# A change to a kernel

A Trainium2 kernel in raw Bass. Each change is traced through the code before it is run; then its result is given, and at the end why.

## The inputs

From the reference program:

~~~python
D_MODEL = 1024
BATCH = 1
SEQ = 512
DEPTH = 1
HEAD_DIM = 64
MIX_WIDTH = D_MODEL
ATTN_WIDTH = MIX_WIDTH // 2
ATTN_Q_HEADS = ATTN_WIDTH // HEAD_DIM
ATTN_KV_HEADS = 2
KV_WIDTH = ATTN_KV_HEADS * HEAD_DIM
WINDOW = 128
ATTN_BLOCK = 128
RWKV_WIDTH = MIX_WIDTH // 4
RWKV_HEADS = RWKV_WIDTH // HEAD_DIM
DECAY_LORA = 64
ICLR_LORA = 64
RWKV_LN_EPS = 64e-5
GLA_VAL_WIDTH = MIX_WIDTH // 4
GLA_HEADS = 4
GLA_VAL_DIM = GLA_VAL_WIDTH // GLA_HEADS
GLA_KEY_WIDTH = GLA_VAL_WIDTH // 2
GLA_KEY_DIM = GLA_KEY_WIDTH // GLA_HEADS
GLA_GATE_LORA = 16
GLA_GATE_NORMALIZER = 16.0
GLA_CHUNK = 64
IN_SPLITS = (ATTN_WIDTH, KV_WIDTH, KV_WIDTH, ATTN_WIDTH,
             3 * RWKV_WIDTH, RWKV_WIDTH,
             GLA_KEY_WIDTH, GLA_KEY_WIDTH, GLA_VAL_WIDTH, GLA_VAL_WIDTH)
IN_WIDTH = 2 * ATTN_WIDTH + 2 * KV_WIDTH + 4 * RWKV_WIDTH + 2 * GLA_KEY_WIDTH + 2 * GLA_VAL_WIDTH
NORM_EPS = 1e-6
DEPTH_2 = 2
N_META = 16
BLOCK_Q = 128
ROPE_THETA = 10000.0
RMS_EPS = 1e-6
def setup_inputs(seed=0):
    out = dict(first_inputs(seed))
    for name, value in second_inputs(seed + 1).items():
        if name != "x":
            out[name + "_2"] = value
    return out
def setup_inputs(seed=0):
    import zlib
    import numpy as np
    out = dict(_drawn_inputs(seed))
    spreads = {}
    factors = {'attn_sinks': 4.357,
     'rwkv_mu_w': 8.0,
     'rwkv_a0': 4.001,
     'rwkv_k_k': 5.165,
     'rwkv_k_a': 2.887,
     'rwkv_ln_w': 3.394,
     'rwkv_ln_b': 4.687,
     'gla_gk_b': 3.448,
     'gla_norm_w': 3.373,
     'da_lambda_q1_2': 8.0,
     'da_subln_2': 3.265,
     'dsa_norm_2': 4.327,
     'dsa_idx_k_norm_2': 5.623,
     'ffn_norm_2': 2.877,
     'ffn_conv_b_2': 2.923}
    for name, (base, spread) in spreads.items():
        noise = np.random.default_rng([zlib.crc32(name.encode()), seed]).standard_normal(out[name].shape)
        drawn = base * np.exp(spread * noise) if base else spread * noise
        out[name] = __import__('jax').numpy.asarray(drawn.astype(out[name].dtype))
    for name, factor in factors.items():
        out[name] = (out[name] * factor).astype(out[name].dtype)
    return out
~~~

## The kernel

This version passes the check below. Parts that the changes do not touch are left out, as marked.

~~~python
import math
from contextlib import ExitStack
import numpy as np
from concourse import mybir
P = 128
D = 1024
KT = D // P
T1 = 512
META = 16
T2 = T1 + META
HALF = T2 // 2
FFN = 2816
# ... lines 13 to 33 left out
N_OUT = 8
N_DA = 24
N_DSA = 31
N_UP = 2 * FT
N_DOWN = 3 * KT
S_IN1 = N_ADA
S_OUT1 = S_IN1 + N_IN1
S_DA = S_OUT1 + N_OUT
S_DAO = S_DA + N_DA
S_UP0 = S_DAO + N_OUT
S_DOWN0 = S_UP0 + N_UP
S_DSA = S_DOWN0 + N_DOWN
S_DSAO = S_DSA + N_DSA
# ... lines 47 to 49 left out
def build(nc, ins, out_t):
# ... lines 51 to 55 left out
    AX = mybir.AxisListType
    ctx = ExitStack()
    def sb(name, shape, dt=F32):
        return ctx.enter_context(nc.sbuf_tensor(name, shape, dt))
    def sem(name):
        return ctx.enter_context(nc.semaphore(name))
    class Steps:
        def __init__(self, eng, counter):
            self.eng, self.counter, self.n = eng, counter, 0
        def did(self, ins):
            ins.then_inc(self.counter, 1)
            self.n += 1
            return ins
        def settle(self):
            self.eng.wait_ge(self.counter, self.n)
        def link(self, ins):
            self.did(ins)
            self.settle()
    psum = ctx.enter_context(nc.psum_tensor("banks", [P, 8, 512], F32))
    h = sb("h", [P, KT, T2])
    cols = sb("cols", [P, NCOL])
    ident = sb("ident", [P, P])
    ones = sb("ones", [P, P])
    identb = sb("identb", [P, P], BF16)
    causalb = sb("causalb", [P, P], BF16)
# ... lines 81 to 83 left out
    stat = sb("stat", [P, 4, 8])
    stat2 = sb("stat2", [P, 8])
    nlam = stat2[:, 4:5]
# ... lines 87 to 90 left out
    first = ExitStack()
# ... lines 92 to 98 left out
    class Carve:
        def __init__(self, base, size):
            self.base, self.size, self.at = base, size, 0
        def take(self, *dims):
            n = int(np.prod(dims))
            v = self.base[:, self.at:self.at + n]
            self.at += n
            assert self.at <= self.size, (self.at, self.size)
            names = "abcd"[:len(dims)]
            if len(dims) == 1:
                return v
            return v.rearrange("p (" + " ".join(names) + ") -> p " + " ".join(names), **dict(zip(names[:-1], dims[:-1])))
# ... lines 111 to 135 left out
    p1 = c1.take(2, 2, 256)
# ... lines 137 to 198 left out
    ARENA2 = 29376
# ... lines 200 to 202 left out
    hn_hi = sb("hn_hi", [P, KT, T2], F32R)
    hn_lo = sb("hn_lo", [P, KT, T2], F32R)
    sq = sb("sq", [P, 2, T2])
    second = ExitStack()
    arena2 = second.enter_context(nc.sbuf_tensor("arena2", [P, ARENA2], F32))
    cb = Carve(arena2, ARENA2)
# ... lines 209 to 220 stand in the diff
    sel = prob_flat[:, 4:8, :]
    assert cb.at <= ARENA2 - 8 * 2 * T2 - 5 * 1024
# ... lines 223 to 236 stand in the diff
    heads_out.enter_context(nc.sbuf_tensor("ahead_of_o_lo", [P, 2 * T2], F32))
    o_lo = heads_out.enter_context(nc.sbuf_tensor("o_lo", [P, KT, T2], F32R))
    heads_out.enter_context(nc.sbuf_tensor("ahead_of_o_hi", [P, ARENA2 - 8 * 2 * T2 - 10 * T2], F32))
# ... lines 240 to 242 left out
    third.enter_context(nc.sbuf_tensor("tables_again", [P, 2 * T2], F32))
# ... lines 244 to 246 left out
    u_c = third.enter_context(nc.sbuf_tensor("u_c", [P, 4, T2], F32))
# ... lines 248 to 255 stand in the diff
    raw_loaded = [sem(f"raw_loaded{r}") for r in range(RAW)]
    names = """r_sums r_pointwise r_inputs r_norm_pe r_norm_dve r_norm_act slot_used params_in x_in consts_in meta_in out_stored dve_step act_step
# ... lines 258 to 268 left out
    scattered = [sem(f"scattered{i}") for i in range(2)]
    S = {n: sem(n) for n in names}
# ... lines 271 to 275 left out
    def halves(v):
        return v.rearrange("p (a b) -> p a b", a=2)
# ... lines 278 to 302 left out
    TILES = [(n, min(P, T2 - n * P)) for n in range(5)]
# ... lines 304 to 306 left out
    LA_PE, LA_DVE, LA_ACT = 3, 2, 2
    def keys(n):
        return min((n + 1) * P, T2)
    def banks_of(b, n):
        if n < 4:
            return psum[:, b, 0:keys(n)]
# ... lines 313 to 324 stand in the diff
    def turned(j):
# ... lines 326 to 328 left out
    UNITS = [(hd, n, w) for hd in range(8) for n, w in TILES]
    HEAD_UNITS = [(hd, n, w) for hd in range(16) for n, w in TILES]
    def sc_sb(v, n):
# ... lines 332 to 343 stand in the diff
        if k == 0:
            return square_sum(v)
        return prob1(1 + k % 2) if v == 2 else sq[:, k % 2, :]
    def tensor_block2(pe):
        mm = nc.tensor.matmul
# ... lines 349 to 358 stand in the diff
            return ins_
        def norm_sum(v):
            pe.wait_ge(S["sq_used"], (KT - 1) * (v - 1))
            for a in range(2):
                last = mm(psum[:, 6 + a, 0:HALF], ones[:, :], square_sum(v)[:, a * HALF:(a + 1) * HALF], start=True, stop=True)
            last.then_inc(S["norm_sum"], 1)
        def project(s0, groups, v, free, after=None):
# ... lines 366 to 377 left out
        def v_transpose(j, base):
            pe.wait_ge(S["v_ch"], base + j + 1)
            if j >= 1:
                pe.wait_ge(S["v_tok"], base + j)
            for n, w in TILES:
                dst = psum[:, 6, n * P:(n + 1) * P] if n < 4 else psum[0:16, 7, 0:P]
                last = nc.tensor.transpose(dst, vch[:, j % 2, n * P:n * P + w], ident[:, :])
            last.then_inc(S["v_tr"], 1)
        def dsa_attention():
# ... lines 387 to 398 left out
            def transposes(u):
# ... lines 400 to 402 left out
                for j in range(n + 1):
                    kj = TILES[j][1]
                    last = nc.tensor.transpose(psum[0:kj, 6, j * w:(j + 1) * w], prob1(u % 4)[0:w, j * P:j * P + kj], ident[0:w, 0:w])
                last.then_inc(S["a_tr"], 1)
            def values(u):
                hd, n, w = HEAD_UNITS[u]
                pe.wait_ge(S["a_pt"], 40 + u + 1)
                pe.wait_ge(S["a_o"], 16 + u)
                e = hd // 2 * P
                for j in range(n + 1):
                    kj = TILES[j][1]
                    last = mm(psum[:, 7, 0:w], vtok[0:kj, j, e:e + P], pt[0:kj, u % 2, j * w:(j + 1) * w], start=j == 0, stop=j == n)
                last.then_inc(S["a_pv"], 1)
            for u in range(LA_PE):
                scores(u)
            for u in range(80):
                if u + LA_PE < 80:
                    scores(u + LA_PE)
                transposes(u)
# ... lines 422 to 465 stand in the diff
            last.then_inc(S["hd_tr"], 1)
        def last_rows():
            for j in range(8):
# ... lines 469 to 498 stand in the diff
                    pe.wait_ge(S["o_split"], j)
# ... lines 500 to 518 left out
        def ffn(i, v, s_up, s_down, base):
            def free(g):
                if g < 3:
                    residual_read(g, base - 8)
                else:
                    pe.wait_ge(S["u_evac"], N_UP * i + g - 2)
            project(s_up, range(N_UP), v, free)
            n = s_down
            for g in range(KT):
# ... lines 528 to 531 left out
                for part in range(3):
# ... lines 533 to 537 left out
                    last.then_inc(S["slot_used"], 1)
                    n += 1
# ... lines 540 to 564 stand in the diff
            if g < 3:
                residual_read(g, 8)
# ... lines 567 to 579 stand in the diff
        pe.wait_ge(S["ki_sq"], 1)
# ... lines 581 to 593 left out
        for i, (n, hd) in enumerate([(n, hd) for n in range(1, 5) for hd in range(8)]):
# ... lines 595 to 622 left out
    def pool_block2(pool):
        g = nc.gpsimd
        def weight_rest(n):
            pool.wait_ge(S["w_hi_done"], n - S_DA + 1)
            w = (n - S_DA) % SPLIT
            g.tensor_tensor(w_lo[:, w, :], raw[:, (n - S_DA) % RAW, :], w_hi[:, w, :].bitcast(F32), ALU.subtract).then_inc(S["w_split_p"], 1)
        def output_rests(base):
# ... lines 630 to 639 stand in the diff
        if n >= N_SLOTS:
            return
        act.wait_ge(S["slot_used"], max(S_DA, n - SPLIT + 1))
# ... lines 643 to 645 left out
    def act_block2(act):
        A = nc.scalar.activation
        st = Steps(act, S["act_step"])
        st.n = 1
# ... lines 650 to 653 left out
        def ahead(n):
            weight_high(act, n + SPLIT)
# ... lines 656 to 661 left out
        def norm_root(v):
            act.wait_ge(S["norm_var"], v + 1)
            A(rs[:, :], rs[:, :], ACT.Sqrt).then_inc(S["norm_std"], 1)
# ... lines 665 to 670 left out
        def scatter(i, p, dst):
            act.wait_ge(S["rope_done"], i + 1)
            for r in range(4):
                m = 4 * p + r
# ... lines 675 to 704 stand in the diff
                    act.wait_ge(S["hd_sum"], hd)
                A(osq, otok[:, :, hd * P:(hd + 1) * P], ACT.Square).then_inc(S["hd_sq"], 1)
            def root(batch, a, b):
                act.wait_ge(S["hd_var"], batch + 1)
# ... lines 709 to 723 stand in the diff
                    root(0, 0, 6)
# ... lines 725 to 730 left out
        def dsa_attention():
            def exps(u):
                hd, n, w = HEAD_UNITS[u]
                act.wait_ge(S["a_max"], 40 + u + 1)
                p = sc_sb(prob1(u % 4), n)
                A(p, p, ACT.Exp, bias=stat[0:w, u % 4, 1:2], accum_out=stat[0:w, u % 4, 2:3]).then_inc(S["a_exp"], 1)
            def out(u):
# ... lines 738 to 741 left out
                if u % 10 == 9:
                    act.wait_ge(S["a_o"], 16 + u + 1)
                    A(o_hi[:, u // 10, :], oT[:, u // 10, :], ACT.Copy).then_inc(S["o_hi"], 1)
            for u in range(LA_ACT):
                exps(u)
            for u in range(80):
# ... lines 748 to 754 stand in the diff
        def ffn(i, v, s_up):
            def product_high(m):
                act.wait_ge(S["prod_done"], FT * i + m + 1)
                A(a_hi[:, m, :], u_c[:, (2 * m + 1) % 4, :], ACT.Copy).then_inc(S["a_hi_done"], 1)
# ... lines 759 to 772 left out
        def to_q(m):
            return qz[:, m // 2, m % 2, :]
        def to_plain_q(m):
# ... lines 776 to 791 stand in the diff
        act.dma_start(sinT, ins["sinT"]).then_inc(S["rope_in"], 16)
# ... lines 793 to 809 left out
        for i, (n, hd) in enumerate([(n, hd) for n in range(1, 5) for hd in range(8)]):
# ... lines 811 to 828 left out
    def vector_block2(ve, st):
        V = nc.vector
        def weight_low(n):
            if n >= N_SLOTS:
                return
            ve.wait_ge(S["w_hi_done"], n - S_DA + 1)
            w = (n - S_DA) % SPLIT
            V.tensor_tensor(w_lo[:, w, :], raw[:, (n - S_DA) % RAW, :], w_hi[:, w, :].bitcast(F32), ALU.subtract).then_inc(S["w_split_d"], 1)
# ... lines 837 to 846 left out
        def norm_scale(v, between=None):
            ve.wait_ge(S["norm_sum"], v + 1)
            V.tensor_scalar(halves(rs[:, :]), psum[:, 6:8, 0:HALF], 1.0 / D, EPS, ALU.mult, ALU.add).then_inc(S["norm_var"], 1)
# ... lines 850 to 852 left out
            st.link(V.reciprocal(rs[:, :], rs[:, :]))
# ... lines 854 to 862 stand in the diff
            if lows and g:
                weight_low(s0 + g + 2)
            ve.wait_ge(S["slot_used"], s0 + g + 2)
            if i >= 2:
                ve.wait_ge(scattered[i % 2], 128 * (i // 2))
            a, b = pair(g), pair(g + 1)
            V.tensor_tensor(halves(rope_t(i, 0)), a, cos2, ALU.mult)
            V.tensor_tensor(halves(rope_t(i, 1)), b, sin2, ALU.mult)
            V.tensor_tensor(halves(rope_t(i, 2)), a, sin2, ALU.mult)
# ... lines 872 to 878 stand in the diff
            def to_tokens(j):
                ve.wait_ge(S["v_tr"], base + j + 1)
                V.tensor_copy(vtok[:, 0:4, j * P:(j + 1) * P], psum[:, 6, :].rearrange("p (n m) -> p n m", n=4))
                V.tensor_copy(vtok[0:16, 4, j * P:(j + 1) * P], psum[0:16, 7, 0:P]).then_inc(S["v_tok"], 1)
            for j in range(8):
                ve.wait_ge(S["slot_used"], s0 + g0 + j + 1)
                V.tensor_tensor(halves(vch[:, j % 2, :]), pair(g0 + j), rs2, ALU.mult).then_inc(S["v_ch"], 1)
# ... lines 886 to 894 left out
        def output_low(j, base, gain=None):
            ve.wait_ge(S["o_hi"], base + j + 1)
            low_half(o_lo[:, j, 0:4 * P], turned(j), o_hi[:, j, 0:4 * P], gain).then_inc(S["o_split"], 1)
# ... lines 898 to 921 stand in the diff
                if half:
                    V.tensor_copy(otok[0:16, 4, hd * P:(hd + 1) * P], out_bank(4))
                V.tensor_copy(otok[:, n:n + 2, hd * P:(hd + 1) * P], psum[:, 7, n * P:(n + 2) * P].rearrange("p (n m) -> p n m", n=2)).then_inc(S["a_o"], 1)
# ... lines 925 to 927 left out
            def variance(a, b):
                ve.wait_ge(S["hd_sum"], b)
                r = slice(5 * a, 5 * b)
                first = esum[:, 10 * a:10 * b:2]
                st.link(V.scalar_tensor_tensor(out=oeps[:, r], in0=first, scalar=EPS, in1=first, op0=ALU.mult, op1=ALU.mult))
                V.scalar_tensor_tensor(out=oroot[:, r], in0=osum[:, r], scalar=1.0 / P, in1=oeps[:, r], op0=ALU.mult, op1=ALU.add).then_inc(S["hd_var"], 1)
            def inverse(batch, a, b):
                ve.wait_ge(S["hd_std"], batch + 1)
                st.link(V.reciprocal(oroot[:, 5 * a:5 * b], oroot[:, 5 * a:5 * b]))
            def scale(hd):
# ... lines 938 to 956 stand in the diff
                    outputs(hd, 0)
                if hd and n == 3:
# ... lines 959 to 964 stand in the diff
            square_sums(7)
# ... lines 966 to 972 left out
        def dsa_attention():
            def soft(u):
                hd, n, w = HEAD_UNITS[u]
                s = stat[0:w, u % 4, :]
                ve.wait_ge(S["a_sc"], 40 + u + 1)
                if u >= 4:
                    ve.wait_ge(S["a_tr"], 40 + u - 3)
                bias = sc_sb(sel[:, n - 1, :], n) if n else causalf[:, :]
                st.link(V.tensor_tensor_reduce(out=sc_sb(prob1(u % 4), n), in0=banks_of(n, n), in1=bias, scale=0.125, scalar=-BIG,
                                               op0=ALU.add, op1=ALU.max, accum_out=s[:, 0:1]))
                V.tensor_scalar(s[:, 1:2], s[:, 0:1], -1.0, None, ALU.mult).then_inc(S["a_max"], 1)
# ... lines 984 to 990 stand in the diff
            for u in range(LA_DVE):
# ... lines 992 to 1052 left out
        st.did(V.tensor_scalar(stat2[:, 4:5], stat2[:, 4:5], -LAMBDA_INIT, None, ALU.add))
        st.link(V.tensor_scalar(stat2[:, 5:6], col("subln"), 1.0 - LAMBDA_INIT, None, ALU.mult))
# ... lines 1055 to 1066 stand in the diff
        norm_scale(4, S_DSA + 2)
# ... lines 1068 to 1078 left out
        st.link(V.scalar_tensor_tensor(out=halves(rope_t(1, 0)), in0=psum[:, 6:8, 0:HALF], scalar=1.0 / 256, in1=halves(rope_t(1, 1)),
                                       op0=ALU.mult, op1=ALU.mult))
# ... lines 1081 to 1104 left out
        for i, (n, hd) in enumerate([(n, hd) for n in range(1, 5) for hd in range(8)]):
# ... lines 1106 to 1159 left out
        for dst, name in ((bones, "bones"), (causalf[:, :], "causalf"), (rmask[:, :], "rmask"),
                          (lvlmask[:, :, :], "lvlmask"), (glamask[:, :, :], "glamask"), (diagmask[:, :], "diagmask"), (gblock[:, :], "gblock"),
                          (reset64[:, :], "reset64"), (reset128[:, :], "reset128")):
# ... lines 1163 to 1181 left out
    def _(pe):
        mm = nc.tensor.matmul
        def slot(n):
            pe.wait_ge(w_loaded[n % RING], 16 * (n // RING + 1))
            return ring[:, n % RING, :].rearrange("p (k m) -> p k m", k=KT)
# ... lines 1187 to 1502 left out
    def _(act):
        A = nc.scalar.activation
        st = Steps(act, S["act_step"])
# ... lines 1506 to 1512 left out
        def take(item):
            if item < 8 and item != 0:
                act.wait_ge(S["slot_used"], S_IN1 + item + 1)
            elif item == 0:
                act.wait_ge(S["lora_done"], 1)
            elif item < 13:
                act.wait_ge(S["lora_done"], 2 + item - 8)
            else:
                act.wait_ge(S["slot_used"], S_IN1 + item - 5 + 1)
            return in_bank(item)
        def evac(dst, item, func=ACT.Copy, part=slice(0, P), **kw):
# ... lines 1524 to 1544 left out
        evac(gz, 12, ACT.Identity, bias=col("gk_b")).then_inc(done, 1)
# ... lines 1546 to 1569 left out
        LATE = ([(zb[:, j, 1:T1 + 1], 1.0) for j in range(6)] + [(gq, 32.0 ** -0.5), (gk, 1.0)] + [(gv[:, j, :], 1.0) for j in range(2)]
# ... lines 1571 to 1658 left out
    def _(ve):
        V = nc.vector
        st = Steps(ve, S["dve_step"])
# ... lines 1662 to 1681 left out
        st.link(V.scalar_tensor_tensor(out=small[:, 8:16], in0=ada[:, 8:16], scalar=1.0, in1=col("norm_pre", 0, 8), op0=ALU.add, op1=ALU.mult))
# ... lines 1683 to 1687 left out
            V.tensor_scalar(h1[:, k, 1:T1 + 1], h1[:, k, 1:T1 + 1], ada[:, k:k + 1], None, ALU.add).then_inc(S["hn_ready"], 1)
# ... lines 1689 to 1707 left out
        V.scalar_tensor_tensor(out=norm_tmp[:, 0:T1], in0=gz, scalar=-1.0, in1=gz, op0=ALU.mult, op1=ALU.min).then_inc(S["g_absz"], 1)
        ve.wait_ge(S["g_ln"], 1)
        st.link(V.scalar_tensor_tensor(out=gz, in0=gz, scalar=0.0, in1=norm_tmp[:, 0:T1], op0=ALU.min, op1=ALU.subtract))
# ... lines 1711 to 1774 left out
        def g_take(lv):
            if lv == 0:
                ve.wait_ge(S["g_zero"], 1)
            for hd in range(0, 4, 2):
                ve.wait_ge(S["g_score"], 4 * lv + hd + 2)
                if lv < 7:
                    at = g_at[:, hd:hd + 2, :].rearrange("p h (n a w) -> p h n a w", a=2, w=1 << lv)[:, :, :, 1, :]
# ... lines 1782 to 1919 left out
def _groups(w):
    k, m = w.shape
    return w.reshape(k // P, P, m // P, P).transpose(2, 1, 0, 3).reshape(m // P, P, k)
# ... lines 1923 to 1931 left out
def _rope_split(w, heads):
    k = w.shape[0]
    return w.reshape(k, heads // 4, 4, 2, 32).transpose(0, 1, 3, 2, 4).reshape(k, heads * 64)
def _vec(v):
    return v.reshape(-1, P).T
def _layout(a):
# ... lines 1938 to 1940 left out
    cut = np.cumsum([512, 128, 128, 512, 768, 256, 128, 128, 256, 256])
# ... lines 1942 to 1950 left out
    qkv = one["da_w_qkv_2"]
# ... lines 1952 to 1963 stand in the diff
        _groups(_pad_cols(wi, P)),
# ... lines 1965 to 2002 left out
def _constants():
# ... lines 2004 to 2029 left out
    return {
# ... lines 2031 to 2035 left out
        "cosT": np.tile(np.cos(ang).T, (4, 1)).astype(f32), "sinT": np.tile(np.sin(ang).T, (4, 1)).astype(f32),
    }
def kernel(**inputs):
# ... lines 2039 to 2042 left out
    ins = {k[3:]: nc.dram_tensor(k, v.shape, mybir.dt.from_np(v.dtype), kind="ExternalInput").ap() for k, v in arrays.items()}
# ... lines 2044 to 2048 left out
~~~

## The check

Each version is built for the chip and then run in the instruction-level simulator with its race detector on. The run must end, and the outputs must be finite and agree with the reference within bounds. A version can fail by a data race, a semaphore race, a deadlock, NaN or inf, wrong values, a read of memory that it has not written, or a refusal by the build. The simulator fills memory that was never written with NaN and refuses most reads of bytes that still belong to an earlier tile.

## Change 1, to the kernel above

~~~diff
--- before.py
+++ after.py
@@ -209,12 +209,12 @@
     cosT = cb.take(T2)
     sinT = cb.take(T2)
     kz = cb.take(8, T2)
-    rope_at = cb.at
     rope_buf = cb.take(2, 4, T2)
     oT = rope_buf.rearrange("p a b t -> p (a b) t")
     vch = cb.take(2, T2)
     wch = vch[:, 0, :]
     pt = cb.take(2, 4 * P)
+    prob_at = cb.at
     prob_buf = cb.take(4, 2, T2)
     prob_flat = prob_buf.rearrange("p a b t -> p (a b) t")
     ki2 = prob_flat[:, 3, :]
@@ -223,14 +223,23 @@
     cb.at = ARENA2 - 8 * 2 * T2 - 5 * 1024
     vtok = cb.take(5, 1024)
     qz = cb.take(8, 2, T2)
-    qs = qz.rearrange("p a b t -> p (a b) t")[:, 0:8, :]
-    otok = arena2[:, rope_at:rope_at + 5 * D].rearrange("p (n m) -> p n m", n=5)
-    cd = Carve(arena2[:, ARENA2 - 8 * T2:ARENA2], 8 * T2)
-    esum = cd.take(80)
-    osum = cd.take(40)
-    oroot = cd.take(40)
-    oeps = cd.take(40)
-    osq = cd.take(5, P)
+    da = Carve(arena2, ARENA2)
+    da.at = prob_at
+    otok = da.take(5, D)
+    vhead = da.take(4, D)
+    da.at = ARENA2 - 8 * 2 * T2
+    qs = da.take(8, T2)
+    prob_pair = da.take(2, 2, T2)
+    esum = da.take(80)
+    osum = da.take(40)
+    oroot = da.take(40)
+    oeps = da.take(40)
+    osq = da.take(5, P)
+    vlast = da.take(D)
+    elast = da.take(8)
+    rlast = da.take(8)
+    clast = da.take(1)
+    prob_four = rope_buf.rearrange("p a (c b) t -> p (a c) b t", c=2)
     qiz = vtok.rearrange("p a b -> p (a b)")[:, 0:8 * T2].rearrange("p (a b t) -> p a b t", a=4, b=2)
     second.close()
     heads_out = ExitStack()
@@ -248,8 +257,8 @@
     third.close()
     def rope_t(i, j):
         return rope_buf[:, i % 2, j, :]
-    def prob(u, c):
-        return prob_buf[:, u % 4, c, :]
+    def prob(u):
+        return prob_pair[:, u % 2] if u <= 30 else prob_four[:, u % 4]
     def prob1(j):
         return prob_flat[:, j, :]
     w_loaded = [sem(f"w_loaded{r}") for r in range(RING)]
@@ -313,12 +322,13 @@
         return psum[0:16, b:b + 2, 0:HALF]
     def idx_bank(i, n):
         return banks_of(2 * (i % 3), n)
-    def sc_bank(n, c):
-        return banks_of(2 * (n % 3) + c if n < 4 else 2 + 2 * c, n)
-    def sc_banks(n):
-        if n < 4:
-            return psum[:, 2 * (n % 3):2 * (n % 3) + 2, 0:keys(n)]
-        return psum[0:16, 2:6, 0:HALF].rearrange("p (c a) t -> p c a t", c=2)
+    def sc_at(u):
+        return 4 if u <= 30 else 2 * ((u - 31) % 3)
+    def da_slots(g):
+        return 2 * (g % 2)
+    def da_pair(g):
+        return psum[:, da_slots(g):da_slots(g) + 2, 0:HALF]
+    STEP_AT = (6, 10, 14, 19, 23, 28, 32, 36, 41, 45)
     def out_bank(n, c=0, width=P):
         at = n % 4 * P + c * width
         return psum[0:TILES[n][1], 7, at:at + width]
@@ -332,12 +342,13 @@
         return v[:, 0:keys(n)] if n < 4 else halves(v[0:16, :])
     def hn_base(v):
         return KT * (v - 1)
-    POOL_SLOTS = range(S_DSA + 7, S_DSAO + 2)
+    POOL_DA = range(S_DA + 3, S_DAO + 2)
+    POOL_DSA = range(S_DSA + 7, S_DSAO + 2)
     def split_of(n):
-        if n in POOL_SLOTS:
-            return S["w_split_p"], n - POOL_SLOTS.start + 1
-        earlier = n - S_DA + 1
-        return S["w_split_d"], earlier if n < POOL_SLOTS.start else earlier - len(POOL_SLOTS)
+        on_pool = len(range(POOL_DA.start, min(n + 1, POOL_DA.stop))) + len(range(POOL_DSA.start, min(n + 1, POOL_DSA.stop)))
+        if n in POOL_DA or n in POOL_DSA:
+            return S["w_split_p"], on_pool
+        return S["w_split_d"], n - S_DA + 1 - on_pool
     def square_sum(v):
         return prob1(0) if v == 2 else u_c[:, 0, :]
     def square(v, k):
@@ -349,10 +360,10 @@
         def slot(n):
             pe.wait_ge(*split_of(n))
             return [w[:, (n - S_DA) % SPLIT, :].rearrange("p (k m) -> p k m", k=KT) for w in (w_hi, w_lo)]
-        def both(g, w, x, j, k, first, last):
+        def both(g, w, x, j, k, first, last, at=None):
             for a in range(2):
                 t = slice(a * HALF, (a + 1) * HALF)
-                o = psum[:, 2 * (g % 3) + a, 0:HALF]
+                o = psum[:, (2 * (g % 3) if at is None else at) + a, 0:HALF]
                 mm(o, w[0][:, j, :], x[0][:, k, t], start=first, stop=False)
                 mm(o, w[0][:, j, :], x[1][:, k, t], start=False, stop=False)
                 ins_ = mm(o, w[1][:, j, :], x[0][:, k, t], start=False, stop=last)
@@ -422,44 +433,99 @@
                 if u:
                     values(u - 1)
             values(79)
-        def pair_scores(u, masked, free):
+        def da_scores(u):
             hd, n, w = UNITS[u]
-            if hd:
-                free(u - (2, 2, 3, 3, 2)[n])
-            elif n >= 3:
-                free(u - (0, 0, 0, 3, 2)[n])
-            for a in range(1 if n < 4 else 2):
+            if u <= 30:
+                pe.wait_ge(S["a_exp"], u)
+            elif u < 34:
+                pe.wait_ge(S["v_tok"], 8)
+                pe.wait_ge(S["a_exp"], 31)
+            else:
+                pe.wait_ge(S["a_exp"], u - 2)
+            if n == 0 and hd % 2 == 0:
+                for b in range(2):
+                    pe.wait_ge(scattered[b], 128 * (hd // 2 + 1))
+            b = sc_at(u)
+            if n < 4:
                 for c in range(2):
                     r = slice(64 * c, 64 * c + 64)
-                    q = qs[r, hd, n * P:n * P + w]
-                    o = sc_bank(n, c)
-                    if n < 4:
-                        last = mm(o, q, kz[r, hd, 0:keys(n)], start=True, stop=not masked)
-                    else:
-                        last = mm(o[:, a, :], q, kz[r, hd, a * HALF:(a + 1) * HALF], start=True, stop=not (masked and a))
-            if masked:
+                    mm(psum[:, b + c, 0:keys(n)], qs[r, hd, n * P:n * P + w], kz[r, hd, 0:keys(n)], start=True, stop=False)
                 for c in range(2):
-                    o = sc_bank(n, c)
-                    if n < 4:
-                        last = mm(o[:, n * P:(n + 1) * P], identb[:, :], causalb[:, :], start=False, stop=True)
-                    else:
-                        last = mm(o[:, 1, 4 * P - HALF:HALF], identb[:, 0:16], causalb[:, 0:16], start=False, stop=True)
+                    last = mm(psum[:, b + c, n * P:(n + 1) * P], identb[:, :], causalb[:, :], start=False, stop=True)
+            else:
+                for a in range(2):
+                    for c in range(2):
+                        r = slice(64 * c, 64 * c + 64)
+                        mm(psum[32 * c:32 * c + 16, b + a, 0:HALF], qs[r, hd, n * P:n * P + w], kz[r, hd, a * HALF:(a + 1) * HALF], start=True, stop=a == 0)
+                for c in range(2):
+                    last = mm(psum[32 * c:32 * c + 16, b + 1, 4 * P - HALF:HALF], identb[:, 0:16], causalb[:, 0:16], start=False, stop=True)
             last.then_inc(S["a_sc"], 1)
-        def prob_transposes(t, u, c):
+        def da_turn(u):
             hd, n, w = UNITS[u]
-            if t:
-                pe.wait_ge(S["a_pt"], t)
+            w = w if n < 4 else 48
+            pe.wait_ge(S["a_prob"], u + 1)
+            if u:
+                pe.wait_ge(S["a_pt"], u)
             for j in range(n + 1):
                 kj = TILES[j][1]
-                last = nc.tensor.transpose(psum[0:kj, 6, j * w:(j + 1) * w], prob(u, c)[0:w, j * P:j * P + kj], ident[0:w, 0:w])
+                last = nc.tensor.transpose(psum[0:kj, 6, j * w:(j + 1) * w], prob(u)[0:w, 0, j * P:j * P + kj], ident[0:w, 0:w])
             last.then_inc(S["a_tr"], 1)
-        def prob_values(t, u, c, e, width):
+        def da_values(u):
             hd, n, w = UNITS[u]
-            pe.wait_ge(S["a_pt"], t + 1)
+            if n == 0:
+                pe.wait_ge(S["v_tok"], hd + 1)
+            if hd or n > 1:
+                pe.wait_ge(S["a_o"], 2 * hd + (n > 1))
+            pe.wait_ge(S["a_pt"], u + 1)
             for j in range(n + 1):
                 kj = TILES[j][1]
-                last = mm(out_bank(n, c, width), pt[0:kj, t % 2, j * w:(j + 1) * w], vtok[0:kj, j, e:e + width], start=j == 0, stop=j == n)
+                v = (vhead[:, j] if j < 4 else vlast)[0:kj, hd * P:(hd + 1) * P]
+                if n < 4:
+                    last = mm(out_bank(n), pt[0:kj, u % 2, j * w:(j + 1) * w], v, start=j == 0, stop=j == n)
+                else:
+                    mm(out_bank(n), pt[0:kj, u % 2, j * 48:j * 48 + 16], v, start=j == 0, stop=False)
+                    last = mm(out_bank(n), pt[0:kj, u % 2, j * 48 + 32:j * 48 + 48], v, start=False, stop=j == n)
             last.then_inc(S["a_pv"], 1)
+        def da_step(u):
+            da_turn(u)
+            da_scores(u + 1)
+            if u:
+                da_values(u - 1)
+        def da_v_transpose(j):
+            pe.wait_ge(S["v_ch"], j + 1)
+            at = da_slots(6 * (j // 2) + 4 + j % 2)
+            for n, w in TILES:
+                dst = psum[:, at, n * P:(n + 1) * P] if n < 4 else psum[0:16, at + 1, 0:P]
+                last = nc.tensor.transpose(dst, vch[:, j % 2, n * P:n * P + w], ident[:, :])
+            last.then_inc(S["v_tr"], 1)
+        def da_free(g):
+            group, r = divmod(g - 2, 6)
+            if g >= 2 and r < 4:
+                pe.wait_ge(S["rope_read"], 4 * group + r + 1)
+            elif g >= 2:
+                pe.wait_ge(S["v_tok"], 2 * group + r - 3)
+        def da_project():
+            for g in range(N_DA):
+                group, r = divmod(g, 6)
+                w = slot(S_DA + g)
+                da_free(g)
+                for k in range(KT):
+                    if g == 0:
+                        pe.wait_ge(S["hn_ready"], hn_base(2) + k + 1)
+                    last = both(g, w, (hn_hi, hn_lo), k, k, k == 0, k == KT - 1, at=da_slots(g))
+                    if k == KT - 1:
+                        last.then_inc(S["slot_used"], 1)
+                    if k == 3 and r == 5:
+                        da_v_transpose(2 * group)
+                    if k == 3 and r == 0 and group:
+                        da_v_transpose(2 * group - 1)
+                    if g == 6 and k == 4:
+                        da_scores(0)
+                    if group and 8 * r + k in STEP_AT:
+                        da_step(10 * (group - 1) + STEP_AT.index(8 * r + k))
+                if g == 0:
+                    norm_sum(2)
+            da_v_transpose(7)
         def output_transposes(j):
             for n in range(4):
                 last = nc.tensor.transpose(turned(j)[:, n * P:(n + 1) * P], otok[:, n, j * P:(j + 1) * P], ident[:, :])
@@ -469,30 +535,24 @@
                 last = nc.tensor.transpose(turned_last(j), otok[0:16, 4, j * P:(j + 1) * P], ident[0:16, 0:16])
             last.then_inc(S["o_last_tr"], 1)
         def da_attention():
-            def free(u):
-                pe.wait_ge(S["a_exp"], 2 * (u + 1))
-            def values(u):
-                hd, n, w = UNITS[u]
-                if hd or n > 1:
-                    pe.wait_ge(S["a_o"], 2 * hd + (n > 1))
-                prob_values(u, u, 0, hd * P, P)
-            for u in range(LA_PE):
-                pair_scores(u, True, free)
-            for u in range(40):
+            da_turn(30)
+            da_scores(31)
+            da_scores(32)
+            da_scores(33)
+            da_values(29)
+            for u in range(31, 40):
                 hd, n, w = UNITS[u]
                 if hd == 7:
                     pe.wait_ge(S["a_pt"], u)
                     pe.wait_ge(S["hd_done"], n + 1)
                     output_transposes(n)
-                if u + LA_PE < 40:
-                    pair_scores(u + LA_PE, True, free)
+                if u + 3 < 40:
+                    da_scores(u + 3)
                 if hd == 7:
                     pe.wait_ge(S["o_split"], n + 1)
-                pe.wait_ge(S["a_prob"], u + 1)
-                prob_transposes(u, u, 0)
-                if u:
-                    values(u - 1)
-            values(39)
+                da_turn(u)
+                da_values(u - 1)
+            da_values(39)
             for j in range(5, 8):
                 pe.wait_ge(S["hd_done"], j + 1)
                 if j < 7:
@@ -540,25 +600,10 @@
         pe.wait_ge(S["lam_prod"], 1)
         mm(psum[:, 0, 0:2], ones[:, :], stat2[:, 0:2], start=True, stop=True).then_inc(S["lam_sum"], 1)
         pe.wait_ge(S["lam_exp"], 1)
-        def da_free(g):
-            g -= 3
-            if g < 0:
-                return
-            if g < 16:
-                pe.wait_ge(S["rope_read"], g // 2 + 1)
-            else:
-                pe.wait_ge(S["v_ch"], g - 16 + 1)
-        def da_after(g):
-            if g > 16:
-                v_transpose(g - 17, 0)
-        project(S_DA, range(N_DA), 2, da_free, da_after)
-        v_transpose(7, 0)
-        for b in range(2):
-            pe.wait_ge(scattered[b], 128 * 4)
-        pe.wait_ge(S["v_tok"], 8)
+        da_project()
         da_attention()
         def da_o_free(g):
-            pe.wait_ge(S["a_exp"], 80)
+            pe.wait_ge(S["a_exp"], 40)
         residual(S_DAO, 0, da_o_free)
         ffn(0, 3, S_UP0, S_DOWN0, 8)
         def dsa_free(g):
@@ -567,13 +612,13 @@
                 return
             g -= 3
             if g < 4:
-                pe.wait_ge(S["rope_read"], 8 + g // 2 + 1)
+                pe.wait_ge(S["rope_read"], 16 + g // 2 + 1)
             elif g < 6:
                 pe.wait_ge(S["ki_normed"], 1)
             elif g == 6:
                 pe.wait_ge(S["wi_ch"], 1)
             elif g < 23:
-                pe.wait_ge(S["rope_read"], 10 + (g - 7) // 2 + 1)
+                pe.wait_ge(S["rope_read"], 18 + (g - 7) // 2 + 1)
             else:
                 pe.wait_ge(S["v_ch"], 8 + g - 23 + 1)
         project(S_DSA, range(7), 4, dsa_free)
@@ -630,10 +675,12 @@
             for k in range(KT):
                 pool.wait_ge(S["o_hi"], base + k + 1)
                 g.tensor_tensor(o_lo[:, k, :], oT[:, k, :], o_hi[:, k, :].bitcast(F32), ALU.subtract).then_inc(S["o_split"], 1)
+        for n in POOL_DA:
+            weight_rest(n)
         pool.wait_ge(S["norm_var"], 5)
         g.memset(qiz, 0.0).then_inc(S["zeroed"], 1)
         g.memset(qz, 0.0).then_inc(S["zeroed"], 1)
-        for n in POOL_SLOTS:
+        for n in POOL_DSA:
             weight_rest(n)
         output_rests(8)
     def weight_high(act, n):
@@ -675,30 +722,36 @@
                 for half, src in enumerate((rope_t(i, 0), rope_t(i, 3))):
                     at = 64 * (m % 2) + 32 * half
                     act.dma_start(dst(m)[at:at + 32], src[32 * r:32 * r + 32, :]).then_inc(scattered[i % 2], 16)
-        def copy_pt(t, n, w):
-            act.wait_ge(S["a_tr"], t + 1)
-            if t >= 2:
-                act.wait_ge(S["a_pv"], t - 1)
-            if n < 4:
-                A(pt[:, t % 2, 0:w * (n + 1)], psum[:, 6, 0:w * (n + 1)], ACT.Copy).then_inc(S["a_pt"], 1)
-            else:
-                A(pt[:, t % 2, 0:64], psum[:, 6, 0:64], ACT.Copy)
-                A(pt[0:16, t % 2, 64:80], psum[0:16, 6, 64:80], ACT.Copy).then_inc(S["a_pt"], 1)
         def output_high(j, base, func=ACT.Copy, **kw):
             act.wait_ge(S["hd_tr"], base + j + 1)
             A(o_hi[:, j, 0:4 * P], turned(j), func, **kw).then_inc(S["o_hi"], 1)
         def last_high(layer, func=ACT.Copy, **kw):
             act.wait_ge(S["o_last_tr"], layer + 1)
             A(o_hi[:, :, 4 * P:T2], turned_last(), func, **kw).then_inc(S["o_last_hi"], 1)
+        def da_exps(u):
+            hd, n, w = UNITS[u]
+            act.wait_ge(S["a_max"], u + 1)
+            if u >= 2:
+                act.wait_ge(S["a_tr"], u - (1 if u <= 31 else 3))
+            if n < 4:
+                for c in range(2):
+                    last = A(prob(u)[:, c, 0:keys(n)], psum[:, sc_at(u) + c, 0:keys(n)], ACT.Exp, bias=stat[:, u % 4, c:c + 1], scale=-1.0,
+                             accum_out=esum[:, 2 * u + c:2 * u + c + 1])
+            else:
+                last = A(halves(prob(u)[0:48, 0, :]), psum[0:48, sc_at(u):sc_at(u) + 2, 0:HALF], ACT.Exp, bias=stat[0:48, u % 4, 0:1], scale=-1.0,
+                         accum_out=elast[0:48, hd:hd + 1])
+            last.then_inc(S["a_exp"], 1)
+        def da_copy(u):
+            hd, n, w = UNITS[u]
+            act.wait_ge(S["a_tr"], u + 1)
+            if u >= 2:
+                act.wait_ge(S["a_pv"], u - 1)
+            if n < 4:
+                A(pt[:, u % 2, 0:w * (n + 1)], psum[:, 6, 0:w * (n + 1)], ACT.Copy).then_inc(S["a_pt"], 1)
+            else:
+                A(pt[:, u % 2, 0:192], psum[:, 6, 0:192], ACT.Copy)
+                A(pt[0:16, u % 2, 192:240], psum[0:16, 6, 192:240], ACT.Copy).then_inc(S["a_pt"], 1)
         def da_attention():
-            def exps(u):
-                hd, n, w = UNITS[u]
-                act.wait_ge(S["a_max"], u + 1)
-                if u >= 4:
-                    act.wait_ge(S["a_tr"], u - 3)
-                for c in range(2):
-                    A(sc_sb(prob(u, c), n), sc_bank(n, c), ACT.Exp, bias=stat[0:w, u % 4, c:c + 1], scale=-1.0,
-                      accum_out=esum[0:w, 2 * u + c:2 * u + c + 1]).then_inc(S["a_exp"], 1)
             def square(hd):
                 act.wait_ge(S["a_o"], 2 * (hd + 1))
                 if hd:
@@ -709,15 +762,28 @@
                 A(oroot[:, 5 * a:5 * b], oroot[:, 5 * a:5 * b], ACT.Sqrt).then_inc(S["hd_std"], 1)
             def high(j):
                 output_high(j, 0, ACT.Identity, scale=stat2[:, 5:6])
-            for u in range(LA_ACT):
-                exps(u)
             for u in range(40):
                 hd, n, w = UNITS[u]
+                group, t = u // 10 + 1, u % 10
+                if u == 0:
+                    da_exps(0)
                 if hd == 7:
                     high(n)
-                if u + LA_ACT < 40:
-                    exps(u + LA_ACT)
-                copy_pt(u, n, w)
+                if u < 30:
+                    da_copy(u)
+                    da_exps(u + 1)
+                    if t in (0, 2, 4, 5, 7, 9):
+                        ahead(S_DA + 6 * group + (0, 2, 4, 5, 7, 9).index(t))
+                    if t == 3:
+                        scatter(2 * group, group, to_plain_q)
+                    elif t == 6:
+                        scatter(2 * group + 1, group, to_k)
+                else:
+                    if u == 30:
+                        da_exps(31)
+                    if u + 2 < 40:
+                        da_exps(u + 2)
+                    da_copy(u)
                 if hd and n == 2:
                     square(hd - 1)
                 if hd == 6 and n == 4:
@@ -748,7 +814,13 @@
                 hd, n, w = HEAD_UNITS[u]
                 if u + LA_ACT < 80:
                     exps(u + LA_ACT)
-                copy_pt(40 + u, n, w)
+                act.wait_ge(S["a_tr"], 40 + u + 1)
+                act.wait_ge(S["a_pv"], 40 + u - 1)
+                if n < 4:
+                    A(pt[:, u % 2, 0:w * (n + 1)], psum[:, 6, 0:w * (n + 1)], ACT.Copy).then_inc(S["a_pt"], 1)
+                else:
+                    A(pt[:, u % 2, 0:64], psum[:, 6, 0:64], ACT.Copy)
+                    A(pt[0:16, u % 2, 64:80], psum[0:16, 6, 64:80], ACT.Copy).then_inc(S["a_pt"], 1)
                 if u:
                     out(u - 1)
             out(79)
@@ -776,16 +848,15 @@
             return qs[:, m // 2, :]
         def to_k(m):
             return kz[:, m // 2, :]
-        for i in range(8):
-            ahead(S_DA + 2 * i)
-            if i == 0:
-                norm_root(2)
-            if i:
-                scatter(i - 1, (i - 1) % 4, to_plain_q if i <= 4 else to_k)
-            ahead(S_DA + 2 * i + 1)
-        scatter(7, 3, to_k)
-        for g in range(16, N_DA):
-            ahead(S_DA + g)
+        ahead(S_DA)
+        norm_root(2)
+        ahead(S_DA + 1)
+        ahead(S_DA + 2)
+        scatter(0, 0, to_plain_q)
+        ahead(S_DA + 3)
+        ahead(S_DA + 4)
+        scatter(1, 0, to_k)
+        ahead(S_DA + 5)
         da_attention()
         residual(3, S_DAO, 1, 0, lambda k: col("ffn_norm", k))
         act.dma_start(cosT, ins["cosT"]).then_inc(S["rope_in"], 16)
@@ -854,9 +925,6 @@
         def scale_tables():
             st.did(V.tensor_tensor(cosT, cosT, rs[:, :], ALU.mult))
             st.link(V.tensor_tensor(sinT, sinT, rs[:, :], ALU.mult))
-        def tables_times(f):
-            st.did(V.tensor_scalar(cosT, cosT, f, None, ALU.mult))
-            st.link(V.tensor_scalar(sinT, sinT, f, None, ALU.mult))
         rs2 = halves(rs[:, :])
         cos2, sin2 = halves(cosT), halves(sinT)
         def rope(i, s0, g, lows=True):
@@ -872,7 +940,7 @@
             V.tensor_tensor(halves(rope_t(i, 3)), b, cos2, ALU.mult).then_inc(S["rope_read"], 1)
             if lows and g:
                 weight_low(s0 + g + 3)
-            ve.wait_ge(S["rope_read"], i + 1)
+            ve.wait_ge(S["rope_read"], i + 9)
             V.tensor_tensor(rope_t(i, 0), rope_t(i, 0), rope_t(i, 1), ALU.subtract)
             V.tensor_tensor(rope_t(i, 3), rope_t(i, 3), rope_t(i, 2), ALU.add).then_inc(S["rope_done"], 1)
         def values(s0, g0, base, lows):
@@ -898,24 +966,94 @@
         def last_low(layer, gain=None):
             ve.wait_ge(S["o_last_hi"], layer + 1)
             low_half(o_lo[:, :, 4 * P:T2], turned_last(), o_hi[:, :, 4 * P:T2], gain).then_inc(S["o_last"], 1)
+        def da_first(i, g):
+            ve.wait_ge(S["slot_used"], S_DA + g + 1)
+            if i >= 2:
+                ve.wait_ge(scattered[i % 2], 128 * (i // 2))
+            for j, table in ((0, cos2), (2, sin2)):
+                if i % 2 == 0:
+                    last = V.scalar_tensor_tensor(out=halves(rope_t(i, j)), in0=da_pair(g), scalar=-0.125, in1=table, op0=ALU.mult, op1=ALU.mult)
+                else:
+                    last = V.tensor_tensor(halves(rope_t(i, j)), da_pair(g), table, ALU.mult)
+            last.then_inc(S["rope_read"], 1)
+        def da_second(i, g):
+            ve.wait_ge(S["slot_used"], S_DA + g + 1)
+            for j, table in ((1, sin2), (3, cos2)):
+                if i % 2 == 0:
+                    last = V.scalar_tensor_tensor(out=halves(rope_t(i, j)), in0=da_pair(g), scalar=-0.125, in1=table, op0=ALU.mult, op1=ALU.mult)
+                else:
+                    last = V.tensor_tensor(halves(rope_t(i, j)), da_pair(g), table, ALU.mult)
+            last.then_inc(S["rope_read"], 1)
+        def da_rotated(i):
+            ve.wait_ge(S["rope_read"], 2 * i + 2)
+            V.tensor_tensor(rope_t(i, 0), rope_t(i, 0), rope_t(i, 1), ALU.subtract)
+            V.tensor_tensor(rope_t(i, 3), rope_t(i, 3), rope_t(i, 2), ALU.add).then_inc(S["rope_done"], 1)
+        def da_value_rows(j, g):
+            ve.wait_ge(S["slot_used"], S_DA + g + 1)
+            V.tensor_tensor(halves(vch[:, j % 2, :]), da_pair(g), rs2, ALU.mult).then_inc(S["v_ch"], 1)
+        def da_tokens(j):
+            ve.wait_ge(S["v_tr"], j + 1)
+            at = da_slots(6 * (j // 2) + 4 + j % 2)
+            V.tensor_copy(vhead[:, :, j * P:(j + 1) * P], psum[:, at, :].rearrange("p (n m) -> p n m", n=4))
+            V.tensor_copy(vlast[0:16, j * P:(j + 1) * P], psum[0:16, at + 1, 0:P]).then_inc(S["v_tok"], 1)
+        def da_first_group():
+            st.did(V.memset(esum, 1.0))
+            st.did(V.memset(clast[0:32], 1.0))
+            st.did(V.tensor_copy(clast[32:64], nlam[32:64]))
+            st.link(V.memset(otok[:, 4, :], 0.0))
+            for i in range(2):
+                da_first(i, 2 * i)
+                da_second(i, 2 * i + 1)
+                da_rotated(i)
+            da_value_rows(0, 4)
+            da_tokens(0)
+            da_value_rows(1, 5)
         def da_attention():
-            for b in range(2):
-                ve.wait_ge(scattered[b], 128 * 4)
-            st.did(V.memset(esum, 1.0))
-            st.link(V.memset(otok[:, 4, :], 0.0))
             def soft(u):
                 hd, n, w = UNITS[u]
                 ve.wait_ge(S["a_sc"], u + 1)
-                V.tensor_reduce(stat[0:w, u % 4, 0:2], sc_banks(n), AX.X if n < 4 else AX.XY, ALU.min).then_inc(S["a_max"], 1)
+                b = sc_at(u)
+                if n < 4:
+                    last = V.tensor_reduce(stat[:, u % 4, 0:2], psum[:, b:b + 2, 0:keys(n)], AX.X, ALU.min)
+                else:
+                    last = V.tensor_reduce(stat[0:48, u % 4, 0:1], psum[0:48, b:b + 2, 0:HALF], AX.XY, ALU.min)
+                last.then_inc(S["a_max"], 1)
             def combine(u):
                 hd, n, w = UNITS[u]
                 s = stat[0:w, u % 4, :]
-                e = esum[0:w, 2 * u:2 * u + 2]
-                ve.wait_ge(S["a_exp"], 2 * (u + 1))
-                st.link(V.reciprocal(s[:, 2:3], e[:, 1:2]))
-                st.link(V.scalar_tensor_tensor(out=s[:, 3:4], in0=e[:, 0:1], scalar=nlam[0:w], in1=s[:, 2:3], op0=ALU.mult, op1=ALU.mult))
-                p0, p1 = (prob(u, c)[0:w, 0:keys(n)] for c in range(2))
-                V.scalar_tensor_tensor(out=p0, in0=p1, scalar=s[:, 3:4], in1=p0, op0=ALU.mult, op1=ALU.add).then_inc(S["a_prob"], 1)
+                ve.wait_ge(S["a_exp"], u + 1)
+                if n < 4:
+                    e = esum[0:w, 2 * u:2 * u + 2]
+                    st.link(V.reciprocal(s[:, 2:3], e[:, 1:2]))
+                    st.link(V.scalar_tensor_tensor(out=s[:, 3:4], in0=e[:, 0:1], scalar=nlam[0:w], in1=s[:, 2:3], op0=ALU.mult, op1=ALU.mult))
+                    p0, p1 = (prob(u)[0:w, c, 0:keys(n)] for c in range(2))
+                    V.scalar_tensor_tensor(out=p0, in0=p1, scalar=s[:, 3:4], in1=p0, op0=ALU.mult, op1=ALU.add).then_inc(S["a_prob"], 1)
+                else:
+                    r = rlast[0:48, hd:hd + 1]
+                    st.link(V.reciprocal(r, elast[0:48, hd:hd + 1]))
+                    st.link(V.tensor_tensor(r, r, clast[0:48], ALU.mult))
+                    p0 = prob(u)[0:48, 0, :]
+                    V.tensor_scalar(p0, p0, r, None, ALU.mult).then_inc(S["a_prob"], 1)
+            def with_projections(group, t):
+                g = 6 * group
+                if t == 0:
+                    da_first(2 * group, g)
+                elif t == 2:
+                    da_second(2 * group, g + 1)
+                elif t == 3:
+                    da_rotated(2 * group)
+                elif t == 4:
+                    da_first(2 * group + 1, g + 2)
+                elif t == 5:
+                    da_second(2 * group + 1, g + 3)
+                elif t == 6:
+                    da_rotated(2 * group + 1)
+                elif t == 7:
+                    da_value_rows(2 * group, g + 4)
+                elif t == 8:
+                    da_tokens(2 * group)
+                elif t == 9:
+                    da_value_rows(2 * group + 1, g + 5)
             def outputs(hd, half):
                 n = 2 * half
                 ve.wait_ge(S["a_pv"], 5 * hd + (2, 5)[half])
@@ -938,19 +1076,27 @@
                 o = otok[:, :, hd * P:(hd + 1) * P]
                 r = oroot[:, 5 * hd:5 * hd + 5].rearrange("p (n o) -> p n o", o=1)
                 V.tensor_tensor(o, o, r.to_broadcast([P, 5, P]), ALU.mult).then_inc(S["hd_done"], 1)
-            for u in range(LA_DVE):
-                soft(u)
             for u in range(40):
                 hd, n, w = UNITS[u]
+                if u % 10 == 0:
+                    da_tokens(2 * (u // 10) + 1)
+                if u == 0:
+                    soft(0)
                 if hd == 7:
                     if n == 0:
                         inverse(0, 0, 6)
                     scale(n)
-                if u + LA_DVE < 40:
-                    soft(u + LA_DVE)
-                if hd == 7:
-                    output_low(n, 0, stat2[:, 5:6])
-                combine(u)
+                if u < 30:
+                    combine(u)
+                    soft(u + 1)
+                else:
+                    if u == 30:
+                        soft(31)
+                    if u + 2 < 40:
+                        soft(u + 2)
+                    if hd == 7:
+                        output_low(n, 0, stat2[:, 5:6])
+                    combine(u)
                 if hd and n == 0:
                     outputs(hd - 1, 1)
                 if n == 2:
@@ -959,6 +1105,8 @@
                     square_sums(hd - 1)
                 if hd == 6 and n == 3:
                     variance(0, 6)
+                if u < 30:
+                    with_projections(u // 10 + 1, u % 10)
             scale(5)
             outputs(7, 1)
             output_low(5, 0, stat2[:, 5:6])
@@ -984,7 +1132,7 @@
             def normalise(u):
                 hd, n, w = HEAD_UNITS[u]
                 s = stat[0:w, u % 4, :]
-                ve.wait_ge(S["a_exp"], 80 + u + 1)
+                ve.wait_ge(S["a_exp"], 40 + u + 1)
                 st.link(V.reciprocal(s[:, 3:4], s[:, 2:3]))
                 p0 = prob1(u % 4)[0:w, 0:keys(n)]
                 V.tensor_scalar(p0, p0, s[:, 3:4], None, ALU.mult).then_inc(S["a_prob"], 1)
@@ -1055,12 +1203,7 @@
         norm_scale(2, S_DA + 2)
         ve.wait_ge(S["rope_in"], 32)
         scale_tables()
-        weight_low(S_DA + 3)
-        for i in range(8):
-            if i in (0, 4):
-                tables_times(-0.125 if i == 0 else -8.0)
-            rope(i, S_DA, 2 * i)
-        values(S_DA, 16, 0, True)
+        da_first_group()
         da_attention()
         residual(3, S_DAO, 1, 0, lambda k: col("ffn_norm", k))
         ffn(0, 3, S_UP0, S_DOWN0, 8, lambda k: col("dsa_norm", k))
@@ -1952,12 +2095,14 @@
     up, down = f["ffn_w_up_2"], f["ffn_w_down_2"]
     def mixed_up(w):
         return w.reshape(D, 2, FT, P).transpose(0, 2, 1, 3).reshape(D, 2 * FFN)
+    def by_head_pair(q, k, v):
+        return np.concatenate([part[2 * i:2 * i + 2] for i in range(4) for part in (q, k, v)], axis=0)
     streams = [
         one["ada_w"][:, 0:2 * D].T.reshape(N_ADA, P, D),
         _groups(lora1), _groups(_pad_cols(one["gla_gk1"], P)), _groups(by_pair(aq)), _groups(ak), _groups(av), _groups(by_pair(ag)),
         _groups(rkv), _groups(gq), _groups(gk), _groups(gv), _groups(rg), _groups(gg),
         _groups(w_out),
-        _groups(_rope_split(qkv[:, :1024], 16)), _groups(_rope_split(qkv[:, 1024:2048], 16)), _groups(qkv[:, 2048:]),
+        by_head_pair(_groups(_rope_split(qkv[:, :1024], 16)), _groups(_rope_split(qkv[:, 1024:2048], 16)), _groups(qkv[:, 2048:])),
         _groups(one["da_w_o_2"]),
         _groups(mixed_up(up[0])), _down(down[0]),
         _groups(_rope_split(qi, 8)), _groups(np.tile(ki[:, :32], (1, 4))), _groups(np.tile(ki[:, 32:], (1, 4))),
~~~

### Trace

1. The diff in order:
   - Arena: `prob_at`, `da` carve, `otok`, `vhead`, `qs`, `prob_pair`, `esum`..`clast`, `prob_four`.
   - `prob(u)`, `sc_at`, `da_slots`, `da_pair`, `STEP_AT`.
   - `POOL_DA`, `split_of`: `w_split_p`, `w_split_d`.
   - PE: `both(at=)`, `da_scores`, `da_turn`, `da_values`, `da_step`, `da_v_transpose`, `da_project`, a new `da_attention`; banks 0-3 for projections, 4-5 for scores up to unit 30, 6 and 7.
   - `a_exp` 80 becomes 40; `rope_read` offsets become 16 and 18.
   - Pool: a loop over `POOL_DA`.
   - ACT: `da_exps`, `da_copy`, and `ahead`/`scatter` moved into the attention loop.
   - DVE: `da_first_group`, `soft`, `combine`, `with_projections`, new loop order; `tables_times` removed.
   - Host: `by_head_pair`.

2. Space. `cosT` and `sinT` take 1056 columns, `kz` and `rope_buf` 4224 each, `vch` 1056, `pt` 1024, so `prob_at` = 11584 if nothing precedes `cosT`. `otok` ends at 16704 and `vhead` at 20800, below 29376 - 8448 = 20928. From there `qs` ends at 25152, `prob_pair` at 27264, the four small arrays at 27464, `osq` at 28104, `vlast` at 29128, and the last 17 columns at 29145, inside 29376. The views do not overlap one another.

3. Weights. `POOL_DA` covers `S_DA+3` to `S_DAO+1`, 23 slots. `split_of(S_DA+3)` gives `w_split_p` 1; the first three slots give `w_split_d` 1 to 3; `S_DAO+2` gives 27 - 23 = 4 on `w_split_d`. ACT's `ahead` covers 0 to 5 first, then `6 * group + 0..5` for groups 1 to 3, hence all 24. Each count has its producer.

4. Projection banks. g=2 reuses banks 0-1 after `rope_read` 1, which `da_first(0, 0)` gives. g=6 waits for `v_tok` 1 because `da_v_transpose(0)`, inside g=5 at k=3, writes banks 0-1. g=8 has `divmod(6, 6)` = (1, 0) and waits for `rope_read` 5, from `da_first(2, 6)`. g=23 waits for `rope_read` 16. These agree.

5. Rows of the last tile: does the n=4 reduction over `psum[0:48, b:b+2, 0:HALF]` read unwritten rows 16-31? For u=4, score banks 4 and 5 were written on 128 partitions by u=3 with `keys(3)` = 512 columns, more than 264. Those rows hold stale but finite values. `da_values` takes only pieces `j*48` to `+16` and `j*48+32` to `+48`, so the stale rows are not consumed. `clast` supplies 1 and `nlam` for the two halves; `esum` stays 1 for n=4, which matches the already normalised probabilities. Nothing goes wrong with the values here.

6. Two row tiles in one bank for n=4: c=0 writes quadrant 0 and c=1 writes quadrant 1 of bank b+a. The Trainium skill's PSUM page measures the error for row tiles in one bank × quadrant, and also quotes a vendor rule that different row tiles may not access one bank at once. That leaves a possible conflict, not a certain one.

7. First pipelined trips. At g=6, k=4, `da_scores(0)` needs `scattered` 128 on both semaphores; scatters 0 and 1 precede on ACT. DVE at u=0 runs `da_tokens(1)` (PE at g=6, k=3), `soft(0)`, `combine(0)`, then `soft(1)`, which needs `a_sc` 2. PE step 0 at k=6 runs `da_turn(0)` (needs `a_prob` 1, from `combine(0)`) and then `da_scores(1)`. For u < 30 DVE puts `combine(u)` before `soft(u + 1)`, matching PE's turn before scores. No cycle.

8. Middle trip, u=9. PE step 9 lies at 45 (g=11, k=5). It runs `da_turn(9)`, then `da_scores(10)`, which needs `scattered` 256; scatters 2 and 3 were issued at t=3 and t=6. DVE's `da_value_rows(3, 11)` follows `soft(10)` and needs `slot_used` for g=11, which PE reaches at k=7. The trip closes, as does u=19 with the same offsets.

9. Last pipelined trip, u=29, at g=23, k=5: `da_turn(29)`, `da_scores(30)`, `da_values(28)`. Now `a_sc` will be 31. DVE at u=29 runs `combine(29)`, bringing `a_prob` to 30, then `soft(30)`, then `da_value_rows(7, 23)`. PE ends the projection with `da_v_transpose(7)`, which needs `v_ch` 8, and gets it.

10. Question: does the hand-over at u=30 keep the turn/combine order? PE enters `da_attention`, whose first lines are `da_turn(30)` and then `da_scores(31)`. `da_turn(30)` executes `pe.wait_ge(S["a_prob"], u + 1)`, i.e. 31. The 31st increment of `a_prob` is attached to the last instruction of `combine(30)`.

11. DVE at u=30 runs `da_tokens(7)`, satisfied by `v_tr` 8. It then takes the `else` branch: `if u == 30: soft(31)`, then `soft(32)`, and only afterwards `combine(u)`. `soft(31)` executes `ve.wait_ge(S["a_sc"], u + 1)`, i.e. 32. `a_sc` stands at 31, and its 32nd increment belongs to `da_scores(31)`, which PE issues after `da_turn(30)`. So PE waits for `combine(30)`, DVE for `da_scores(31)`, and each stands behind the other's wait in its queue.

12. Could another increment free either wait? In the printed lines `a_prob` is raised only by `combine` and by the later `normalise`; `a_sc` only by `da_scores` and the later DSA scores, whose waits start at 40 + u + 1, fixing the DA total at 40. The Trainium skill's PSUM page says the VectorE queue is strict FIFO, and says of TensorE that only LDWEIGHTS is pulled ahead while MATMULs stay in program order. A blocked wait is not overtaken. ACT does not help either: its u=30 trip begins with `da_exps(31)`, needing `a_max` 32 from `soft(31)`.

13. Remaining places, briefly. `rope` waits `i + 9`: 16 DA increments plus i - 8 + 1, consistent. DSA `normalise` at 40 + u + 1 follows 40 DA increments of `a_exp`. `prob_four` from u=31 overwrites `rope_buf` only after `scattered` 512, waited for at `da_scores(30)`.

14. Weighing. The cycle in steps 10 to 12 does not depend on timing: it is met on every schedule, once 30 units are done. The row-tile question of step 6 is only possible, though its n=4 scores come sooner. The forecast is a hang, with PE held at `a_prob` 31 and DVE at `a_sc` 32.

Verdict before the run: it deadlocks (chance of passing: 4 in 100).

### Result

The version deadlocked.

~~~text
DeadlockException: Deadlock detected!
simulate(): machine quiescent with 29 timeline(s) still parked — deadlock:
  core 0 I-14811: parked on SemWait { wait: SyncWait { sync_type: semaphore, id: 135, ant_name: Some("norm_var"), wait_mode: sem_ge_imm, wait_value: Some(5), wait_reg: None }, receive_overhead_ns: 35 }
  core 0 I-15617: parked on SemWait { wait: SyncWait { sync_type: semaphore, id: 214, ant_name: Some("a_max"), wait_mode: sem_ge_imm, wait_value: Some(32), wait_reg: None }, receive_overhead_ns: 4 }
  core 0 I-18580: parked on SemWait { wait: SyncWait { sync_type: semaphore, id: 213, ant_name: Some("a_sc"), wait_mode: sem_ge_imm, wait_value: Some(32), wait_reg: None }, receive_overhead_ns: 7 }
[cut]
~~~

## Trying a fix

Steps 10 to 12 found it: `a_sc` 32 is DVE's `soft(31)`, `a_max` 32 ACT's `da_exps(31)`, `norm_var` 5 Pool waiting downstream. PE's `a_prob` 31 is in the cut part. Issuing `da_scores(31)` to `da_scores(33)` before `da_turn(30)` matches the later loop.

~~~diff
--- before.py
+++ after.py
@@ -536,8 +536,8 @@
             last.then_inc(S["o_last_tr"], 1)
         def da_attention():
-            da_turn(30)
             da_scores(31)
             da_scores(32)
             da_scores(33)
+            da_turn(30)
             da_values(29)
             for u in range(31, 40):
~~~

The three score calls need only `v_tok` 8 and `a_exp` 31, both reachable before `combine(30)`. DVE can then pass `soft(31)` and `soft(32)` and release `da_turn(30)`. Banks 0 to 5 are free by those waits, and no count or space changes. From unit 31 scores already lead turns by three. The remaining risk is a fault after unit 30 that the hang hid, such as in the output hand-over or the DSA layer. Chance of passing: 80 in 100.

The patched version passed the check.

The pass confirms that the moved calls end the circular wait and that no later fault shows in this check; the patched version was not run on a chip. The patch cures the fault by reordering the PE's queue alone. It puts `da_turn(30)` behind three score groups. The failing run's printed message names the waits of DVE, ACT and Pool only; that the PE stood at `a_prob` 31, in the cut part, is read from the code. `combine(30)` ahead of `soft(31)` on DVE is another place to mend.

## Why change 1 failed

A wait cannot end when its only possible increment stands behind another wait of the same cycle. The rule rests on the program's own order: each engine's queue holds its instructions in the order in which the code issues them. Before the change the PE ran scores `LA_PE` = 3 units ahead from the start, and DVE its softs `LA_DVE` = 2 ahead, so each soft before a `combine` had its scores. A chip would hang too: the waits are in the program, and the Trainium skill's PSUM page calls the VectorE queue strict FIFO.

The trace in hindsight. Steps 10 and 11 hold and decided the case, and step 12 holds in ruling out any other increment. Recounting agrees: `a_sc` reaches 31 through `da_scores(30)`, `a_prob` reaches 30 through `combine(29)`, and the arena view ends at 29145 if nothing precedes `cosT`.

Step 6's doubt about row tiles sharing a bank stays open for the chip. The patched version leaves those lines alone and passes the check, which does not settle the vendor's rule. The finding did not lean on left-out lines.

To carry over. When a software pipeline changes its lookahead part-way, write each engine's order at the hand-over trip side by side, and check that every wait's increment is not queued behind a wait in the same cycle.
